# A change to a kernel

A Trainium2 kernel in raw Bass. Each change is traced through the code before it is run; then its result is given, and at the end why.

## The inputs

From the reference program:

~~~python
D_MODEL = 1024
BATCH = 1
SEQ = 512
DEPTH = 1
HG_HEADS = 4
HG_KDIM = 128
HG_VDIM = 128
HG_WIDTH = HG_HEADS * HG_KDIM
HG_CHUNK = 64
ATT_GROUPS = ((128, 1), (512, 4), (2048, 16))
ATT_HEADS_PER_GROUP = 4
ATT_HEAD_DIM = 128
N_ATT_HEADS = ATT_HEADS_PER_GROUP * len(ATT_GROUPS)
ATT_QKV_WIDTH = N_ATT_HEADS * ATT_HEAD_DIM
ATT_WIDTH = ATT_HEADS_PER_GROUP * ATT_HEAD_DIM
ATT_BLOCK = 128
ALIBI_MAX = 8.0
COL_WIDTHS = (HG_WIDTH, HG_WIDTH, HG_HEADS * HG_VDIM, HG_HEADS * HG_VDIM,
              ATT_QKV_WIDTH, ATT_QKV_WIDTH, ATT_QKV_WIDTH, D_MODEL, D_MODEL)
IN_COLS = sum(COL_WIDTHS)
D_FF = 2816
CONV_W = 3
N_MOD = 6
EPS = 1e-6
kernel_name = "hybrid_hgrn2_dilated_attn_convffn_adaln"
_drawn_inputs = setup_inputs
def setup_inputs(seed: int = 0) -> dict:
    key = jax.random.key(seed)
    ks = jax.random.split(key, 18)
    nrm = jax.random.normal
    f32 = jnp.float32
    D = D_MODEL
    return {
        "x": nrm(ks[0], (BATCH, SEQ, D), f32),
        "c": nrm(ks[1], (BATCH, D), f32),
        "w_ada": nrm(ks[2], (DEPTH, D, N_MOD * D), f32) * (0.5 * D ** -0.5),
        "b_ada": nrm(ks[3], (DEPTH, N_MOD * D), f32) * 0.01,
        "g_norm_mix": 1.0 + 0.02 * nrm(ks[4], (DEPTH, D), f32),
        "w_in": nrm(ks[5], (DEPTH, D, IN_COLS), f32) * D ** -0.5,
        "lb_logits": 0.1 * nrm(ks[6], (DEPTH + 1, HG_WIDTH), f32),
        "g_hg_norm": 1.0 + 0.02 * nrm(ks[7], (DEPTH, HG_HEADS, HG_VDIM), f32),
        "w_branch_a": nrm(ks[8], (DEPTH, HG_HEADS * HG_VDIM, D), f32) * (HG_HEADS * HG_VDIM) ** -0.5,
        "w_branch_b": nrm(ks[9], (DEPTH, ATT_WIDTH, D), f32) * ATT_WIDTH ** -0.5,
        "w_out": nrm(ks[10], (DEPTH, D, D), f32) * D ** -0.5,
        "g_norm_ffn": 1.0 + 0.02 * nrm(ks[11], (DEPTH, D), f32),
        "w_up": nrm(ks[12], (DEPTH, D, 2 * D_FF), f32) * D ** -0.5,
        "conv_w": nrm(ks[13], (DEPTH, CONV_W, D_FF), f32) * CONV_W ** -0.5,
        "conv_b": 0.01 * nrm(ks[14], (DEPTH, D_FF), f32),
        "w_down": nrm(ks[15], (DEPTH, D_FF, D), f32) * D_FF ** -0.5,
        "g_final": 1.0 + 0.02 * nrm(ks[16], (D,), f32),
    }
def setup_inputs(seed=0):
    import zlib
    import numpy as np
    out = dict(_drawn_inputs(seed))
    spreads = {}
    factors = {'b_ada': 3.143,
     'g_norm_mix': 4.412,
     'lb_logits': 8.0,
     'g_hg_norm': 7.074,
     'g_norm_ffn': 13.767,
     'conv_b': 39.059,
     'g_final': 8.287}
    for name, (base, spread) in spreads.items():
        noise = np.random.default_rng([zlib.crc32(name.encode()), seed]).standard_normal(out[name].shape)
        drawn = base * np.exp(spread * noise) if base else spread * noise
        out[name] = __import__('jax').numpy.asarray(drawn.astype(out[name].dtype))
    for name, factor in factors.items():
        out[name] = (out[name] * factor).astype(out[name].dtype)
    return out
~~~

## The kernel

This version passes the check below. Parts that the changes do not touch are left out, as marked.

~~~python
from contextlib import ExitStack
import numpy as np
import concourse.bass as bass
from concourse import mybir
F32 = mybir.dt.float32
F32R = mybir.dt.float32r
I8 = mybir.dt.int8
ALU = mybir.AluOpType
ACT = mybir.ActivationFunctionType
AX_X = mybir.AxisListType.X
P = 128
D = 1024
S = 512
KT = D // P
TT = S // P
HEADS = 4
# ... lines 17 to 23 left out
D_FF = 2816
FT = D_FF // P
EPS = 1e-6
# ... lines 27 to 30 left out
U_HQ, U_HF, U_HI = 0, 2, 4
U_PAIR = 6
U_HG = U_PAIR + 3 * PAIRS
U_GA = U_HG + 2
U_GB = U_GA + 4
U_A = U_GB + 4
U_B = U_A + 2
U_OUT = U_B + 2
U_UP = U_OUT + 4
U_DOWN = U_UP + FT
N_UNITS = U_DOWN + FT // 2
C_HG, C_AQ = 3 * HW, 4 * HW
C_AK, C_AV = C_AQ + NG * HW, C_AQ + 2 * NG * HW
# ... lines 44 to 56 stand in the diff
    _n = MOD_FIRST + sum(len(v) for v in MOD_UNITS.values())
    MOD_UNITS[_u] = tuple(range(_n, _n + (2 if _u in MOD_TWICE else 1)))
# ... lines 59 to 64 left out
def plan_banks():
    uses, table, turn = [0] * 8, {}, {"gemm": 0, "small": 0, "rows": 0, "start": 0, "mod1": 0, "fourth": 0, "turn": 0, "out": 0}
# ... lines 67 to 91 left out
    for half in range(2):
# ... lines 93 to 101 left out
def tiles_of(u):
# ... lines 103 to 105 left out
    if U_A <= u < U_OUT:
        return 4
    return 2 if u < U_OUT else 0
def small_products(u):
# ... lines 110 to 116 stand in the diff
    if u == SLOT_UPD:
        names += [("upd", c) for c in range(NCHUNK - 1)]
# ... lines 119 to 152 left out
def layer_kernel(nc, x, c, w_ada, b_ada, g_norm_mix, w_in, lb_logits, g_hg_norm, w_branch_a, w_branch_b, w_out,
                 g_norm_ffn, w_up, conv_w, conv_b, w_down, g_final, out):
    with ExitStack() as ctx:
        BASE = 16512
        def at(name, kb, shape, dt=F32):
            return nc.alloc_sbuf_tensor_at(name, shape, dt, offset=BASE + int(kb * KB))
        raw = [at(f"w_raw{i}", 120 + 8 * i, [P, 2048]) for i in range(2)]
        whi = [at(f"w_hi{i}", 136 + 8 * i, [P, 2048], F32R) for i in range(2)]
# ... lines 161 to 166 left out
        x_in = at("x_in", 0, [P, TT, D])
        xn_in = at("xn_in", 16, [P, TT, D])
# ... lines 169 to 171 left out
        hq = at("hq", 0, [P, HEADS, S])
        hk = at("hk", 8, [P, HEADS, S])
# ... lines 174 to 180 stand in the diff
        kd = at("kd", 8, [P, TT - 1, HW])
        st = at("st", 16, [P, NCHUNK - 1, HW])
# ... lines 183 to 209 left out
        x1 = at("x1", 48, [P, TT, D])
        g1_row = at("g1_row", 72, [P, D])
        g2_row = at("g2_row", 112, [P, D])
# ... lines 213 to 220 left out
        squares = at("squares", 184, [P, TT, D])
        masks = at("masks", 116, [P, LEVELS, 2, P // 2], I8)
        diag = at("diag", 118, [P, S], I8)
# ... lines 224 to 227 left out
        def small(name, cols, rows=P, dt=F32):
# ... lines 229 to 233 left out
        ones = small("ones", P)
        ones_r = small("ones_r", P, dt=F32R)
# ... lines 236 to 254 left out
        ssq = small("ssq", 12)
        ssp = small("ssp", 16)
# ... lines 257 to 267 left out
        def sem(name):
            return ctx.enter_context(nc.semaphore(name))
        full = [sem(f"bank_full{b}") for b in range(8)]
        free = [sem(f"bank_free{b}") for b in range(8)]
        raw_in = [sem(f"raw_in{i}") for i in range(2)]
        hi_done = sem("hi_done")
        share_in = [sem(f"share_in{j}") for j in range(KT // 2)]
# ... lines 275 to 281 stand in the diff
        c_in, vec_in = sem("c_in"), sem("vec_in")
# ... lines 283 to 289 left out
        gf_in = sem("gf_in")
        masks_done = sem("masks_done")
        consts = sem("consts")
        dchain = sem("dve_chain")
# ... lines 294 to 297 left out
        sq_done = sem("sq_done")
# ... lines 299 to 306 left out
        ssp_done = sem("ssp_done")
# ... lines 308 to 313 stand in the diff
        osq_done, rs_done, yfull_done, yahi_done, yalo_done = (
# ... lines 315 to 322 left out
        gate_in = [sem(f"gate_in{w}") for w in range(2)]
# ... lines 324 to 330 stand in the diff
            b, n = BANKS[name]
# ... lines 332 to 334 left out
        def filled(ins, name):
            ins.then_inc(full[BANKS[name][0]], 1)
        def ready(eng, name):
            b, n = BANKS[name]
            eng.wait_ge(full[b], n + 1)
            return bank[b]
        def release(ins, name):
            ins.then_inc(free[BANKS[name][0]], 1)
        def evacuated(eng, name):
            b, n = BANKS[name]
            eng.wait_ge(free[b], n + 1)
# ... lines 346 to 382 left out
        def _(sp):
            def rows(dst, r0, src, n):
                sp.dma_start(dst[r0:r0 + n, :], src).then_inc(vec_in, 16)
            def load_unit(u, src, slot):
                sp.wait_ge(hi_done, u - 1)
                sp.wait_ge(lo_done, u - 1)
                width = src.shape[2]
                sp.dma_start(raw[slot][:, :].rearrange("p (k c) -> p k c", c=width), src).then_inc(raw_in[slot], 16)
# ... lines 391 to 475 left out
        def _(pool):
            n_chain = [0]
            def link(ins):
                n_chain[0] += 1
                ins.then_inc(pchain, 1)
                pool.wait_ge(pchain, n_chain[0])
# ... lines 482 to 514 left out
            def low_h(k):
                pool.wait_ge(h_hi_done, k + 1)
                pool.tensor_tensor(h_lo[:, k, :], h_part(k), h_hi[:, k, :].bitcast(F32),
                                   ALU.subtract).then_inc(h_lo_done[k], 1)
            def low_h2(half, k):
                pool.wait_ge(h2_hi_done, half * KT + k + 1)
                pool.tensor_tensor(h_lo[:, k, HALF[half]], h2_part(half, k), h_hi[:, k, HALF[half]].bitcast(F32),
                                   ALU.subtract).then_inc(h2_lo_done[half][1], 1)
# ... lines 523 to 526 left out
            def low_part(u, slot):
                pool.wait_ge(hi_done, u + 1)
# ... lines 529 to 533 left out
            pool.wait_ge(sq_done, TT)
            inverse_root(0, TT)
            def low_share(j, u):
# ... lines 537 to 539 left out
                else:
                    pool.wait_ge(hi_done, u + 1)
                pool.tensor_tensor(wlo[u][:, cols], raw[u][:, cols], whi[u][:, cols].bitcast(F32),
                                   ALU.subtract).then_inc(lo_share if j < KT // 2 - 1 else lo_done, 1)
# ... lines 544 to 569 left out
            low_part(U_UP + 1, 1)
            with pool.Fori(0, (N_UNITS - U_UP) // 2 - 1) as i:
                low_part(2 * i + U_UP + 2, 0)
                low_part(2 * i + U_UP + 3, 1)
            low_part(N_UNITS - 1, 0)
            pool.wait_ge(gf_in, 16)
            def final_weight(t, half):
                cols = slice(512 * half, 512 * half + 512)
                pool.wait_ge(x2_done, 2 * t + half + 1)
# ... lines 579 to 610 stand in the diff
                    else:
                        act.wait_ge(out_used, c + 1)
                elif u > 2:
                    ready(act, ("g", u - 2, tiles_of(u - 2) - 1))
                    if u == 3:
                        act.wait_ge(hi_done, 3)
                high_part(u % 2, 16 * (u // 2 + 1))
            b = ready(act, "cT")
            act.activation(csig[:, :], b[:, 0:KT], ACT.Sigmoid).then_inc(csig_done, 1)
            def first_h(j):
                act.wait_ge(mod1_done, j + 1)
                for k in (2 * j, 2 * j + 1):
# ... lines 623 to 628 left out
                    act.activation(h_hi[:, k, :], h_part(k), ACT.Copy).then_inc(h_hi_done, 1)
            def high_share(j, u):
                cols = slice(512 * j, 512 * j + 512)
                act.activation(whi[u][:, cols], raw[u][:, cols],
                               ACT.Copy).then_inc(hi_share if j < KT // 2 - 1 else hi_done, 1)
            act.wait_ge(consts, 1)
            evacuated(act, "cT")
            for t in range(TT):
                act.wait_ge(x_in_s[t], 16)
                act.activation(squares[:, t, :], x_in[:, t, :], ACT.Square, accum_out=ssq[:, t:t + 1]).then_inc(sq_done, 1)
            act.wait_ge(rstd_done, 1)
            for t in range(TT - 1):
                act.activation(xn_in[:, t, :], x_in[:, t, :], ACT.Copy, scale=rstd[:, t:t + 1]).then_inc(xn_done[0], 1)
# ... lines 642 to 649 left out
            def small_results(u):
                if u in (SLOT_HVT + 1, SLOT_HVT + 2):
                    for t in range(2 * (u - SLOT_HVT) - 2, 2 * (u - SLOT_HVT)):
                        b = ready(act, ("hvT", t))
                        release(act.activation(hv[:, t, :], b[:, :], ACT.Copy), ("hvT", t))
# ... lines 655 to 660 stand in the diff
                    act.wait_ge(kdif_done, 1)
                    act.activation(dec[:, :, :], dec[:, :, :], ACT.Exp).then_inc(ke_done, 1)
                if u == SLOT_O + 1:
                    for h in range(HEADS):
                        b = ready(act, ("o", h))
                        src, dst = (a.rearrange("p (pr two tok) -> p pr two tok", two=2, tok=P)
                                    for a in (b[:, :], o_sb[:, h, :]))
                        act.activation(dst[:, :, 0, :], src[:, :, 0, :], ACT.Copy)
                        release(act.activation(dst[:, :, 1, :], src[:, :, 1, ::-1], ACT.Copy), ("o", h))
                    for h in range(HEADS):
                        act.wait_ge(osq_done, h + 1)
                        act.activation(sq_hi[:, h, :], o_sq[:, h, :], ACT.Copy).then_inc(sqhi_done, 1)
# ... lines 673 to 676 left out
                if u == SLOT_SS + 2:
                    for h in range(HEADS):
                        evacuated(act, ("ss", h))
                        act.activation(o_rs[:, h, :], o_rs[:, h, :], ACT.Exp, scale=-0.5).then_inc(rs_done, 1)
# ... lines 681 to 690 left out
                if u == SLOT_KDT:
# ... lines 692 to 694 left out
                    act.activation(dec[:, :, :], hp[:, :, :], ACT.Exp).then_inc(eg_done, 1)
# ... lines 696 to 703 left out
                if SLOT_BC < u <= SLOT_BC + HEADS:
                    h = u - SLOT_BC - 1
                    act.wait_ge(ybfull_done, h + 1)
                    act.activation(yb_hi[:, h, :], og[:, 0, h, :], ACT.Copy).then_inc(ybhi_done, 1)
# ... lines 708 to 717 left out
            def softmax_exp(p):
                g, h0, _ = pair(p)
                for hh in range(2):
                    act.wait_ge(nmax_done, 2 * p + hh + 1)
                    at_ = 0
                    for q in range(TT):
                        n = sum(b[0] == q for b in blocks_of(p)) * P
                        col = (g * TT + q) * HEADS + h0 + hh
# ... lines 726 to 744 left out
            def evacuate(u):
# ... lines 746 to 766 left out
                elif U_HG <= u < U_GA:
# ... lines 768 to 773 left out
                    for t in range(2):
                        h = 2 * (u - U_HG) + t
                        act.wait_ge(yfull_done, h + 1)
                        act.activation(ya_hi[:, h, :], yh[:, h, :], ACT.Copy).then_inc(yahi_done, 1)
                elif U_GA <= u < U_A:
                    dst, u0 = (sga, U_GA) if u < U_GB else (sgb, U_GB)
# ... lines 780 to 784 left out
                elif U_B <= u < U_OUT:
                    if u == U_B:
                        act.wait_ge(yblo_done, HEADS)
                    for t in range(4):
                        f = 4 * (u - U_B) + t
                        act.wait_ge(mfull_done, f + 1)
                        act.activation(m_hi[:, f, :], sgb[:, f, :], ACT.Copy).then_inc(mhi_done, 1)
# ... lines 792 to 806 left out
            def row_square(c, t):
                cols = slice(512 * c, 512 * c + 512)
                evacuated(act, ("out", c, t))
                act.activation(xn_ffn[:, t, cols], x1[:, t, cols], ACT.Square,
                               accum_out=ssp[:, 4 * t + c:4 * t + c + 1]).then_inc(ssp_done, 1)
            def xn_again(t, cols):
                act.wait_ge(rstd_done, 2 + t)
                act.activation(xn_ffn[:, t, cols], x1[:, t, cols], ACT.Copy,
                               scale=rstd[:, TT + t:TT + t + 1]).then_inc(xn2_done[t], 1)
            def high_pair(half, j):
                k = 2 * j
                act.wait_ge(h2_tmp_done, half * KT // 2 + j + 1)
                act.activation(h_hi[:, k, HALF[half]], h2_part(half, k), ACT.Copy).then_inc(h2_hi_done, 1)
# ... lines 820 to 825 left out
                evacuated(act, ("xT2", half, j))
                act.activation(h_hi[:, k, HALF[half]], h2_part(half, k), ACT.Copy).then_inc(h2_hi_done, 1)
            for u in range(U_UP):
                if u >= 2:
                    unit_high(u + 1)
                small_results(u)
                evacuate(u)
            high_part(1, 8 * (U_UP + 2))
# ... lines 834 to 851 stand in the diff
                    act.activation(gelu[:, t, :], conv[:, t, :], ACT.Gelu_apprx_tanh).then_inc(gelu_done, 1)
                for t in range(2):
                    bk, n = BANKS[f"val{t}"]
# ... lines 855 to 867 stand in the diff
                act.activation(x1[:, t, cols], xg[:, t, cols], ACT.Copy,
                               scale=rstd[:, 2 * TT + t:2 * TT + t + 1]).then_inc(landed, 1)
# ... lines 870 to 885 stand in the diff
                return pe.matmul(o, lhsT, rhs, start=start, stop=stop, **kw)
# ... lines 887 to 891 left out
            filled(transpose(b[:, 0:KT], c_rows[:, :]), "cT")
# ... lines 893 to 944 left out
            def first_two_tiles(u, width):
                slot = 2 if u == 2 else u % 2
# ... lines 947 to 1008 left out
            def scores(p):
                for hh in range(2):
                    for j in range(score_banks(p)):
# ... lines 1012 to 1016 left out
                        col = 0
                        for q, k, n in runs:
                            ins = mm(b[:, col:col + n * P], qa[:, hh, q * P:(q + 1) * P], ka[:, hh, k * P:(k + n) * P])
                            col += n * P
                        filled(ins, ("S", p, hh, j))
            def small(u):
                if u in (SLOT_HVT, SLOT_HVT + 1):
                    for h in range(HEADS):
                        evacuated(pe, ("g", U_HI + h // 2, h % 2))
                    for t in range(2 * (u - SLOT_HVT), 2 * (u - SLOT_HVT) + 2):
                        b = claim(pe, ("hvT", t))
# ... lines 1028 to 1046 stand in the diff
                    z = zz[j % 2]
                    for i in range(2):
                        b = claim(pe, ("lev", j, i))
                        for n in range(4):
                            h, t = 2 * i + n // 2, 2 * (n % 2)
                            ins = mm(b[:, n * P:(n + 1) * P], z[:, h, t * P:(t + 1) * P], z[:, h, (t + 1) * P:(t + 2) * P])
                        filled(ins, ("lev", j, i))
# ... lines 1054 to 1062 left out
                if u == SLOT_O:
# ... lines 1064 to 1067 left out
                    for h in range(HEADS):
                        b = claim(pe, ("o", h))
                        for t in range(TT):
                            tok = slice(t * P, (t + 1) * P)
                            mm(b[:, tok], hv[:, t, h * P:(h + 1) * P], scT[:, h, tok], start=t == 0, stop=False,
                               skip_group_check=True)
                        for c in range(1, NCHUNK):
                            tok = slice(c * P, (c + 1) * P)
# ... lines 1076 to 1085 left out
                for p in range(PAIRS):
# ... lines 1087 to 1101 left out
                    if u == s + 1:
                        for hh in range(2):
# ... lines 1104 to 1106 left out
                            for n in range(n_blocks):
                                j, col = block_bank(p, n)
# ... lines 1109 to 1111 left out
                    if u == s + 2:
# ... lines 1113 to 1118 left out
                        for hh in range(2):
# ... lines 1120 to 1123 left out
                            for n, (q, k) in enumerate(blocks):
                                first = n == 0 or blocks[n - 1][0] != q
                                last = n == len(blocks) - 1 or blocks[n + 1][0] != q
# ... lines 1127 to 1136 left out
                if u in (SLOT_STAT, SLOT_STAT + 1):
                    name, src = (("mT", nmax), ("sT", ssum))[u - SLOT_STAT]
                    for g in range(NG):
                        b = claim(pe, (name, g))
                        for q in range(TT):
                            col = (g * TT + q) * HEADS
# ... lines 1143 to 1205 left out
            def first_values():
                hi, lo = (w[1][:, :].rearrange("p (k c) -> p k c", c=256) for w in (whi, wlo))
                pe.wait_ge(hi_done, U_UP + 2)
# ... lines 1209 to 1215 left out
                pe.wait_ge(lo_done, U_UP + 2)
# ... lines 1217 to 1230 left out
            first_values()
# ... lines 1232 to 1242 stand in the diff
                            claim(pe, ("y", t, half))
                        for kk in range(2):
                            k = 2 * i + kk
                            ins = three_passes(bank[2 * t + half][:, :], [a[:, k, tok] for a in (act_hi, act_lo)],
# ... lines 1247 to 1254 stand in the diff
            def link(ins):
                n_chain[0] += 1
                ins.then_inc(dchain, 1)
                dve.wait_ge(dchain, n_chain[0])
            tt, ts, stt = dve.tensor_tensor, dve.tensor_scalar, dve.scalar_tensor_tensor
            b = ready(dve, "cT")
            dve.wait_ge(csig_done, 1)
            release(tt(csilu[:, :], csig[:, :], b[:, 0:KT], ALU.mult), "cT")
            evacuated(dve, "cT")
            n_part = [0, 0]
            def partial_sums(unit, sums):
                for k in range(KT):
                    dst = sums if k % 2 == 0 else unit[:, 1, :]
# ... lines 1268 to 1277 left out
                tt(sums, sums, unit[:, 1, :], ALU.add).then_inc(part_done, 1)
            def pair_sums(j):
# ... lines 1280 to 1284 left out
                for k in range(KT):
# ... lines 1286 to 1292 left out
                    else:
                        stt(part[:, j % 2, :], ada[j][:, k, :], sc, acc, ALU.mult, ALU.add).then_inc(pair_done, 1)
# ... lines 1295 to 1306 left out
            def low_h(k):
                dve.wait_ge(h_hi_done, k + 1)
                tt(h_lo[:, k, :], h_part(k), h_hi[:, k, :].bitcast(F32), ALU.subtract).then_inc(h_lo_done[k], 1)
            def low_h2(half, k):
                dve.wait_ge(h2_hi_done, half * KT + k + 1)
                tt(h_lo[:, k, HALF[half]], h2_part(half, k), h_hi[:, k, HALF[half]].bitcast(F32),
                   ALU.subtract).then_inc(h2_lo_done[half][0], 1)
# ... lines 1314 to 1316 left out
            ts(xn_in[:, t, :], x_in[:, t, :], rstd[:, t:t + 1], None, ALU.mult).then_inc(xn_done[1], 1)
            for j in range(KT // 2):
                pair_sums(j)
                if j == 0:
# ... lines 1321 to 1323 left out
                    tt(lbd[:, :], vec[:, LB:LB + 4], vec[:, LB + 4:LB + 8], ALU.subtract).then_inc(lbd_done, 1)
# ... lines 1325 to 1329 left out
            dve.wait_ge(raw_in[0], 16)
            dve.tensor_copy(whi[2][:, :], raw[2][:, :]).then_inc(hi_done, 1)
            dve.wait_ge(lb_done, 1)
            link(ts(oml[:, :], lb[:, :], -1.0, 1.0, ALU.mult, ALU.add))
            def make_h2(half, k):
                b = ready(dve, ("xT2", half, k // 2))
                if k >= 4:
                    h2_low_wait(dve, half, k - 4)
# ... lines 1338 to 1343 stand in the diff
                    tt(dist2[:, :], dist2[:, :], dist1[:, :], ALU.add)
                if u == 0:
                    dve.memset(scT[:, :, :], 0.0)
                if u - 2 in MOD_UNITS:
# ... lines 1348 to 1350 left out
                    cols = slice(2 * units[0], 2 * units[0] + n)
                    turned_sums = b[:, 0:n * P].rearrange("p (c q) -> p c q", q=P)
                    release(dve.tensor_reduce(mod[:, cols], turned_sums, AX_X, ALU.add), ("mod2", u - 2))
                    evacuated(dve, ("mod2", u - 2))
                    tt(mod[:, cols], mod[:, cols], vec[:, cols], ALU.add).then_inc(mod2_done, 1)
                if u == max(MOD_UNITS) + 2:
                    dve.wait_ge(mod2_done, len(MOD_UNITS))
# ... lines 1358 to 1371 stand in the diff
                    dc = dec[:, :, :].rearrange("p h (c t) -> p (h c) t", t=CHUNK)
                    tt(dc, pc[:, :, CHUNK - 1:CHUNK].broadcast_to([P, HEADS * NCHUNK, CHUNK]), pc, ALU.subtract).then_inc(kdif_done, 1)
                if u == SLOT_KDT + 1:
                    dve.wait_ge(kdec_done, 1)
                    for t in range(TT - 1):
                        b = ready(dve, ("kdT", t))
# ... lines 1378 to 1384 stand in the diff
                        tt(o_sq[:, h, :], o_sb[:, h, :], o_sb[:, h, :], ALU.mult).then_inc(osq_done, 1)
                    for h in range(HEADS):
                        dve.wait_ge(sqhi_done, h + 1)
                        tt(sq_lo[:, h, :], o_sq[:, h, :], sq_hi[:, h, :].bitcast(F32), ALU.subtract).then_inc(sqlo_done, 1)
# ... lines 1389 to 1425 left out
            def level_scores(j):
                half = 1 << j
                dve.wait_ge(masks_done, j + 1)
                for i in range(2):
                    b = ready(dve, ("lev", j, i))
                    src = b[:, :].rearrange("p (n blk pos tok) -> p n blk pos tok", n=4, pos=2, tok=half)
                    for a in range(2):
                        dst = in_blocks(tiles_by_parity(scT[:, 2 * i:2 * i + 2, :], a), half)[:, :, :, 1 - a, :]
# ... lines 1434 to 1451 left out
            def level_products(j):
                half = 1 << j
                dve.wait_ge(e_done, j + 1)
                for pos, src in ((1, hq), (0, hk)):
                    for a in range(2):
                        z, s, d = (in_blocks(tiles_by_parity(t, n), half)
                                   for t, n in ((zz[j % 2], pos), (src, a), (dec, a)))
                        dst = z[:, :, ::-1, 1 - pos, ::-1] if a else z[:, :, :, pos, :]
# ... lines 1460 to 1479 left out
            def softmax_max(p, hh):
# ... lines 1481 to 1485 left out
                pr = prob[:, hh, :]
# ... lines 1487 to 1499 left out
                else:
                    dist = dist1 if g == 1 else dist2
                    b = ready(dve, ("S", p, hh, 0))
                    for i in range(TT):
                        tok = slice(i * P, (i + 1) * P)
# ... lines 1505 to 1510 left out
                ts(nmax[:, cols], mx[:, 4 * hh:4 * hh + 4], -SCALE, None, ALU.mult).then_inc(nmax_done, 1)
# ... lines 1512 to 1529 left out
            def merge_groups(h):
# ... lines 1531 to 1535 left out
                tt(og[:, 0, h, :], og[:, 0, h, :], og[:, 2, h, :], ALU.add).then_inc(ybfull_done, 1)
                dve.wait_ge(ybhi_done, h + 1)
                tt(yb_lo[:, h, :], og[:, 0, h, :], yb_hi[:, h, :].bitcast(F32), ALU.subtract).then_inc(yblo_done, 1)
# ... lines 1539 to 1545 left out
            def evacuate(u):
                if u < U_HF:
                    for t in range(2):
# ... lines 1549 to 1551 left out
                        release(tt(hq[:, h, :], b[:, :], dec[:, h, :], ALU.mult), ("g", u, t))
                elif u < U_HI:
                    for t in range(2):
# ... lines 1555 to 1563 stand in the diff
                        b = ready(dve, ("g", u, t))
                        src, dst = (a.rearrange("p (pr two tok) -> p pr two tok", two=2, tok=P)
                                    for a in (b[:, :], hv_features[:, h, :]))
                        dve.tensor_copy(dst[:, :, 0, :], src[:, :, 0, :])
                        release(dve.tensor_copy(dst[:, :, 1, ::-1], src[:, :, 1, :]), ("g", u, t))
                elif u < U_HG:
# ... lines 1570 to 1583 left out
                elif u < U_GA:
# ... lines 1585 to 1591 left out
                    for t in range(2):
                        h = 2 * (u - U_HG) + t
                        dve.wait_ge(yahi_done, h + 1)
                        tt(ya_lo[:, h, :], yh[:, h, :], ya_hi[:, h, :].bitcast(F32), ALU.subtract).then_inc(yalo_done, 1)
# ... lines 1596 to 1604 left out
                elif U_B <= u < U_OUT:
                    for t in range(4):
# ... lines 1607 to 1610 left out
                        tt(sgb[:, f, :], sgb[:, f, :], sga[:, f, :], ALU.add).then_inc(mfull_done, 1)
# ... lines 1612 to 1633 left out
            def merged_low(f):
                dve.wait_ge(mhi_done, f + 1)
                tt(m_lo[:, f, :], sgb[:, f, :], m_hi[:, f, :].bitcast(F32), ALU.subtract).then_inc(mlo_done, 1)
            def mean_square(t):
                dve.wait_ge(ssp_done, TT + t + 1)
                stt(ssq[:, TT + t:TT + t + 1], ssp[:, 4 * t + 1:4 * t + 2], 1.0 / D, mean0[:, t:t + 1], ALU.mult,
                    ALU.add).then_inc(ssq_done, 1)
            def xn_again(t, cols):
                dve.wait_ge(rstd_done, 2 + t)
                ts(xn_ffn[:, t, cols], x1[:, t, cols], rstd[:, TT + t:TT + t + 1], None, ALU.mult).then_inc(xn2_done[t], 1)
# ... lines 1644 to 1669 left out
            for u in range(U_UP):
# ... lines 1671 to 1677 left out
                if u == SLOT_KDT:
                    dve.wait_ge(eg_done, 1)
                    for a in range(2):
                        ins = tt(turned_dst(zz[0], a), tiles_by_parity(hq, a), tiles_by_parity(dec, a), ALU.mult)
                    link(ins)
                if u == SLOT_SS + 2:
                    for h in range(HEADS):
# ... lines 1685 to 1698 stand in the diff
                    tt_ = conv[:, t, 1:S]
                    stt(tt_, bank[bk][:, 0:S - 1], CW[:, bass.ds(2 * i + (FT + t), 1)], tt_, ALU.mult,
                        ALU.add).then_inc(tap_done, 1)
                    dve.wait_ge(tap_done, 2 * i + t + 1)
                    tt_ = conv[:, t, 2:S]
                    stt(tt_, bank[bk][:, 0:S - 2], CW[:, bass.ds(2 * i + t, 1)], tt_, ALU.mult,
                        ALU.add).then_inc(free[bk], 1)
                for t in range(2):
                    bk, n = BANKS[f"val{t}"]
                    dve.wait_ge(full[bk], i + (n + 1))
                    dve.wait_ge(gelu_done, 2 * i + t + 1)
                    tt(gelu[:, t, :], gelu[:, t, :], bank[bk][:, :], ALU.mult).then_inc(free[bk], 1)
                for t in range(2):
                    dve.wait_ge(ahi_done, 2 * i + t + 1)
# ... lines 1713 to 1737 stand in the diff
                stt(x1[:, t, cols], x1[:, t, cols], rstd[:, 2 * TT + t:2 * TT + t + 1], gf_row[:, cols], ALU.mult,
                    ALU.mult).then_inc(y_last[t, half], 1)
            for t in range(TT):
# ... lines 1741 to 1752 stand in the diff
def kernel(**inputs):
    import concourse.bacc as _bacc
# ... lines 1755 to 1766 left out
~~~

## The check

Each version is built for the chip and then run in the instruction-level simulator with its race detector on. The run must end, and the outputs must be finite and agree with the reference within bounds. A version can fail by a data race, a semaphore race, a deadlock, NaN or inf, wrong values, a read of memory that it has not written, or a refusal by the build. The simulator fills memory that was never written with NaN and refuses most reads of bytes that still belong to an earlier tile.

## Change 1, to the kernel above

~~~diff
--- before.py
+++ after.py
@@ -44,13 +44,14 @@
 C_GATES = C_AQ + 3 * NG * HW
 LEVELS = 7
 SLOT_DIAG = 4
+SLOT_DIAG_SUM = 5
 SLOT_LEVEL = 6
 SLOT_HVT = 6
 SLOT_KDT, SLOT_UPD, SLOT_O, SLOT_SS = 13, 14, 15, 16
 SLOT_STAT = U_PAIR + 3 * PAIRS + 2
 SLOT_BC = SLOT_STAT + 3
 MOD_FIRST = 8
-OUT_HALVES = ((1, 0), (1, 1), (2, 0), (2, 1), (3, 0), (3, 1))
+OUT_HALVES = ((1, 0), (1, 1), (2, 1), (2, 0), (3, 0), (3, 1))
 MOD_SLOT, MOD_TWICE = 17, (19, 20, 22, 23, 26)
 MOD_UNITS = {}
 for _u in range(MOD_SLOT, MOD_SLOT + 11):
@@ -110,7 +111,7 @@
     names = []
     if u in (SLOT_HVT, SLOT_HVT + 1):
         names += [("hvT", 2 * (u - SLOT_HVT) + t) for t in range(2)]
-    if u == SLOT_DIAG:
+    if u == SLOT_DIAG_SUM:
         names += [("diag", h) for h in range(HEADS)]
     if SLOT_LEVEL <= u < SLOT_LEVEL + LEVELS:
         names += [("lev", u - SLOT_LEVEL, i) for i in range(2)]
@@ -174,7 +175,9 @@
         hp = at("hp", 16, [P, HEADS, S])
         hv = at("hv", 24, [P, TT, HW])
         hv_features = at("hv_features", 104, [P, HEADS, S])
-        hk_turned = at("hk_turned", 96, [P, HEADS, 2, P])
+        qk = at("qk", 76, [P, HEADS, S])
+        qk_hi = at("qk_hi", 64, [P, HEADS, S], F32R)
+        qk_lo = at("qk_lo", 84, [P, HEADS, S], F32R)
         dec = at("dec", 32, [P, HEADS, S])
         zz = [at("z0", 40, [P, HEADS, S]), at("z1", 48, [P, HEADS, S])]
         scT = at("scT", 56, [P, HEADS, S])
@@ -275,7 +278,6 @@
         hi_share, lo_share = sem("hi_share"), sem("lo_share")
         lo_done = sem("lo_done")
         down_used = sem("down_used")
-        gated_down = sem("gated_down")
         out_used = sem("out_weights_used")
         x_in_s = [sem(f"x_landed{t}") for t in range(TT)]
         x_again = sem("x_again")
@@ -308,6 +310,7 @@
         ssq_done = sem("ssq_done")
         sig_done = sem("sig_done")
         f_done, logf_done = sem("f_done"), sem("logf_done")
+        qk_done, qkhi_done, qklo_done = sem("qk_done"), sem("qkhi_done"), sem("qklo_done")
         d1_done, e_done, z_done, p_done = sem("d1_done"), sem("e_done"), sem("z_done"), sem("p_done")
         eg_done, kdif_done, ke_done, kdec_done = sem("eg_done"), sem("kdif_done"), sem("ke_done"), sem("kdec_done")
         sqhi_done, sqlo_done = sem("sqhi_done"), sem("sqlo_done")
@@ -324,7 +327,7 @@
         conv0_done, tap_done, gelu_done, ahi_done, alo_done = (
             sem("conv0_done"), sem("tap_done"), sem("gelu_done"), sem("ahi_done"), sem("alo_done"))
         xg_done = sem("xg_done")
-        mean_last, root_last = sem("mean_last"), sem("root_last")
+        root_last = sem("root_last")
         y_last = {(t, half): sem(f"y_tile{t}_half{half}") for t, half in OUT_HALVES}
         x2_done, y_done, out_done = sem("x2_done"), sem("y_done"), sem("out_done")
         def claim(eng, name):
@@ -579,32 +582,30 @@
                 pool.tensor_tensor(xg[:, t, cols], x1[:, t, cols], gf_row[:, cols], ALU.mult).then_inc(xg_done, 1)
             def last_root(t):
                 col = slice(2 * TT + t, 2 * TT + t + 1)
-                if t < TT - 2:
-                    pool.wait_ge(sq_done, TT + 2 * t + 2)
-                    link(pool.tensor_tensor(ssq[:, col], ssp[:, 2 * t:2 * t + 1], ssp[:, 2 * t + 1:2 * t + 2], ALU.add))
-                    link(pool.tensor_scalar(ssq[:, col], ssq[:, col], 1.0 / D, EPS, ALU.mult, ALU.add))
-                else:
-                    pool.wait_ge(mean_last, t - (TT - 2) + 1)
+                pool.wait_ge(sq_done, TT + 2 * t + 1)
+                link(pool.tensor_scalar(ssq[:, col], ssp[:, 2 * t:2 * t + 1], 1.0, EPS, ALU.mult, ALU.add))
+                pool.wait_ge(sq_done, TT + 2 * t + 2)
+                link(pool.tensor_tensor(ssq[:, col], ssq[:, col], ssp[:, 2 * t + 1:2 * t + 2], ALU.add))
                 pool.tensor_tensor(rstd[:, col], ssq[:, col], mhalf[:, 0:1], ALU.pow).then_inc(root_last, 1)
             final_weight(0, 0)
             final_weight(0, 1)
             last_root(0)
+            final_weight(1, 0)
+            final_weight(1, 1)
             last_root(1)
             final_weight(2, 0)
-            final_weight(2, 1)
+            last_root(2)
             final_weight(3, 0)
-            last_root(2)
             last_root(3)
         @block.scalar
         def _(act):
             def high_part(slot, landed):
                 act.wait_ge(raw_in[slot], landed - 16)
                 act.activation(whi[slot][:, :], raw[slot][:, :], ACT.Copy).then_inc(hi_done, 1)
-            def high_down(i):
-                act.wait_ge(gated_down, i + 1)
-                act.activation(whi[i % 2][:, :], raw[i % 2][:, :], ACT.Copy).then_inc(hi_done, 1)
             def unit_high(u):
-                if u >= U_OUT + 2:
+                if u > U_DOWN + 1:
+                    act.wait_ge(down_used, u - 1 - U_DOWN)
+                elif u >= U_OUT + 2:
                     c, kh = divmod(u - 2 - U_OUT, 2)
                     if kh:
                         ready(act, ("out", c, TT - 1))
@@ -655,6 +656,9 @@
                 if u == SLOT_DIAG:
                     act.wait_ge(f_done, HEADS)
                     act.activation(hp[:, :, :], hp[:, :, :], ACT.Ln).then_inc(logf_done, 1)
+                    for h in range(HEADS):
+                        act.wait_ge(qk_done, h + 1)
+                        act.activation(qk_hi[:, h, :], qk[:, h, :], ACT.Copy).then_inc(qkhi_done, 1)
                 if SLOT_LEVEL <= u < SLOT_LEVEL + LEVELS:
                     level_exp(u - SLOT_LEVEL)
                 if u == SLOT_KDT:
@@ -834,18 +838,14 @@
             for j in range(KT // 2):
                 high_pair(1, j)
             CW = convc[:, :]
-            def next_up(slot, i):
-                high_part(slot, 8 * (U_UP + 4) + 16 * i)
-            def first_down(slot, i):
-                high_down(slot)
-            def up_results(i, high):
+            with act.Fori(0, FT // 2) as i:
                 for t in range(2):
                     bk, n = BANKS[f"gate{t}"]
                     act.wait_ge(full[bk], i + (n + 1))
                     act.activation(conv[:, t, :], bank[bk][:, :], ACT.Identity,
                                    scale=CW[:, bass.ds(2 * i + (2 * FT + t), 1)],
                                    bias=CW[:, bass.ds(2 * i + (3 * FT + t), 1)]).then_inc(conv0_done, 1)
-                high(0, i)
+                high_part(0, 8 * (U_UP + 4) + 16 * i)
                 for t in range(2):
                     bk, n = BANKS[f"gate{t}"]
                     act.wait_ge(free[bk], i + (n + 1))
@@ -855,13 +855,9 @@
                     act.wait_ge(free[bk], i + (n + 1))
                     act.activation(act_hi[:, bass.ds(2 * i + t, 1), :].rearrange("p a s -> p (a s)"), gelu[:, t, :],
                                    ACT.Copy).then_inc(ahi_done, 1)
-                high(1, i)
-            with act.Fori(0, FT // 2 - 1) as i:
-                up_results(i, next_up)
-            up_results(FT // 2 - 1, first_down)
-            for i in range(2, FT // 2):
-                act.wait_ge(down_used, i - 1)
-                high_down(i)
+                high_part(1, 8 * (U_UP + 4) + 16 * i)
+            for u in range(U_DOWN + 2, N_UNITS):
+                unit_high(u)
             def scaled_out(t, cols, landed, weighted):
                 act.wait_ge(xg_done, weighted)
                 act.wait_ge(root_last, t + 1)
@@ -870,16 +866,20 @@
             def square(t, half):
                 act.wait_ge(x2_done, 2 * t + half + 1)
                 cols = slice(512 * half, 512 * half + 512)
-                act.activation(squares[:, t, cols], x1[:, t, cols], ACT.Square,
+                act.activation(squares[:, t, cols], x1[:, t, cols], ACT.Square, scale=D ** -0.5,
                                accum_out=ssp[:, 2 * t + half:2 * t + half + 1]).then_inc(sq_done, 1)
-            for t in range(TT):
-                for half in range(2):
-                    square(t, half)
-                if t == 1:
-                    scaled_out(0, slice(0, D), y_done, 2)
-            for half in range(2):
-                scaled_out(2, slice(512 * half, 512 * half + 512), y_last[2, half], 3 + half)
-            scaled_out(3, slice(0, 512), y_last[3, 0], 5)
+            for t, half in ((0, 0), (0, 1), (1, 0)):
+                square(t, half)
+            scaled_out(0, slice(0, D), y_done, 2)
+            square(1, 1)
+            square(2, 0)
+            scaled_out(1, slice(0, 512), y_last[1, 0], 3)
+            square(2, 1)
+            scaled_out(1, slice(512, D), y_last[1, 1], 4)
+            square(3, 0)
+            square(3, 1)
+            scaled_out(2, slice(0, 512), y_last[2, 0], 5)
+            scaled_out(3, slice(0, 512), y_last[3, 0], 6)
         @block.tensor
         def _(pe):
             def mm(o, lhsT, rhs, start=True, stop=True, **kw):
@@ -1028,19 +1028,13 @@
                         for h in range(HEADS):
                             ins = transpose(b[:, h * P:(h + 1) * P], hv_features[:, h, t * P:(t + 1) * P])
                         filled(ins, ("hvT", t))
-                if u == SLOT_DIAG:
-                    for t in range(4):
-                        evacuated(pe, ("g", U_HQ + t // 2, t % 2))
-                    pe.wait_ge(f_done, HEADS)
+                if u == SLOT_DIAG_SUM:
                     for h in range(HEADS):
                         b = claim(pe, ("diag", h))
-                        for t in range(TT):
-                            tok = slice(t * P, (t + 1) * P)
-                            if t % 2:
-                                ins = mm(b[:, tok], hk_turned[:, h, t // 2, :], hq[:, h, tok][:, ::-1])
-                            else:
-                                ins = mm(b[:, tok], hk[:, h, tok], hq[:, h, tok])
-                        filled(ins, ("diag", h))
+                        pe.wait_ge(qkhi_done, h + 1)
+                        mm(b[:, :], ones_r[:, :], qk_hi[:, h, :], True, False)
+                        pe.wait_ge(qklo_done, h + 1)
+                        filled(mm(b[:, :], ones_r[:, :], qk_lo[:, h, :], False, True), ("diag", h))
                 if SLOT_LEVEL <= u < SLOT_LEVEL + LEVELS:
                     j = u - SLOT_LEVEL
                     pe.wait_ge(z_done, j + 1)
@@ -1232,11 +1226,11 @@
             with pe.Fori(0, FT // 2 - 1) as i:
                 up_tiles("gate", 0, i + 1)
                 up_tiles("val", 1, i + 1)
-            for i in range(FT // 2):
+            def down_tiles(i, tiles):
                 u = U_DOWN + i
                 parts = unit_parts(u, u % 2, 1024)
                 pe.wait_ge(alo_done, 2 * i + 2)
-                for t in range(TT):
+                for t in tiles:
                     tok = slice(t * P, (t + 1) * P)
                     for half in range(2):
                         if i == 0:
@@ -1247,8 +1241,12 @@
                                                [w[:, kk, half * 512:half * 512 + 512] for w in parts], k, FT - 1)
                         if i == FT // 2 - 1:
                             filled(ins, ("y", t, half))
-                if i < FT // 2 - 1:
-                    ins.then_inc(down_used, 1)
+                return ins
+            for i in range(FT // 2 - 2):
+                down_tiles(i, range(TT)).then_inc(down_used, 1)
+            for tiles in ((0, 1), (2, 3)):
+                for i in (FT // 2 - 2, FT // 2 - 1):
+                    down_tiles(i, tiles)
         @block.vector
         def _(dve):
             n_chain = [0]
@@ -1338,6 +1336,12 @@
                 ts(h2_part(half, k), b[:, 0:256], a2[:, k:k + 1], mod[:, 24 + k:25 + k], ALU.mult, ALU.add).then_inc(h2_tmp_done, 1)
             def small_results(u):
                 if u == SLOT_DIAG:
+                    for h in range(HEADS):
+                        q, kk, dst = (a[:, h, :].rearrange("p (pr two tok) -> p pr two tok", two=2, tok=P)
+                                      for a in (hq, hk, qk))
+                        tt(dst[:, :, 0, :], q[:, :, 0, :], kk[:, :, 0, :], ALU.mult)
+                        tt(dst[:, :, 1, ::-1], q[:, :, 1, :], kk[:, :, 1, :], ALU.mult).then_inc(qk_done, 1)
+                    dve.tensor_copy(ones_r[:, :], ones[:, :])
                     dve.wait_ge(consts, 2)
                     link(ts(dint[:, :], dint[:, :], 3, None, ALU.bitwise_and))
                     link(ts(dist2[:, :], dint[:, :], FAR, None, ALU.mult))
@@ -1358,14 +1362,18 @@
                     stt(a2[:, :], mod[:, 32:40], 1.0, vec[:, G_FFN:G_FFN + 8], ALU.add, ALU.mult)
                     link(ts(gp[:, 0:8], mod[:, 16:24], 1.0, None, ALU.add))
                     ts(gp[:, 8:16], mod[:, 40:48], 1.0, None, ALU.add).then_inc(gp_done, 1)
-                if u == SLOT_DIAG + 1:
+                if u == SLOT_DIAG_SUM:
                     for h in range(HEADS):
-                        b = ready(dve, ("diag", h))
-                        release(dve.copy_predicated(scT[:, h, :], diag[:, :], b[:, :]), ("diag", h))
+                        dve.wait_ge(qkhi_done, h + 1)
+                        tt(qk_lo[:, h, :], qk[:, h, :], qk_hi[:, h, :].bitcast(F32), ALU.subtract).then_inc(qklo_done, 1)
                 if SLOT_LEVEL < u <= SLOT_LEVEL + LEVELS:
                     level_scores(u - SLOT_LEVEL - 1)
                 if SLOT_LEVEL <= u < SLOT_LEVEL + LEVELS:
                     level_sums(u - SLOT_LEVEL)
+                if u == SLOT_DIAG_SUM + 1:
+                    for h in range(HEADS):
+                        b = ready(dve, ("diag", h))
+                        release(dve.copy_predicated(scT[:, h, :], diag[:, :], b[:, :]), ("diag", h))
                 if u == SLOT_KDT:
                     dve.wait_ge(p_done, LEVELS)
                     pc = hp[:, :, :].rearrange("p h (c t) -> p (h c) t", t=CHUNK)
@@ -1378,7 +1386,6 @@
                         release(dve.tensor_copy(kd[:, t, :], b[:, :]), ("kdT", t))
                 if u == SLOT_UPD + 1:
                     states()
-                    dve.tensor_copy(ones_r[:, :], ones[:, :])
                 if u == SLOT_O + 1:
                     for h in range(HEADS):
                         evacuated(dve, ("o", h))
@@ -1555,9 +1562,7 @@
                         h = 2 * (u - U_HF) + t
                         evacuated(dve, ("g", u, t))
                         link(ts(hp[:, h, :], dec[:, h, :], oml[:, h:h + 1], lb[:, h:h + 1], ALU.mult, ALU.add))
-                        ts(hk[:, h, :], hp[:, h, :], -1.0, 1.0, ALU.mult, ALU.add)
-                        odd = hp[:, h, :].rearrange("p (pr two tok) -> p pr two tok", two=2, tok=P)[:, :, 1, ::-1]
-                        ts(hk_turned[:, h, :, :], odd, -1.0, 1.0, ALU.mult, ALU.add).then_inc(f_done, 1)
+                        ts(hk[:, h, :], hp[:, h, :], -1.0, 1.0, ALU.mult, ALU.add).then_inc(f_done, 1)
                 elif u < U_PAIR:
                     for t in range(2):
                         h = 2 * (u - U_HI) + t
@@ -1685,14 +1690,7 @@
                         dve.wait_ge(rs_done, h + 1)
                         stt(yh[:, h, :], o_sb[:, h, :], vec[:, G_HG + h:G_HG + h + 1], o_rs[:, h, :], ALU.mult, ALU.mult)
             CW = convc[:, :]
-            def gate_down(i):
-                u = U_DOWN + i
-                dve.wait_ge(raw_in[u % 2], 16 * (u // 2))
-                rows = raw[u % 2][:, :].rearrange("p (k c) -> p k c", c=D)
-                tt(rows, rows, g2_row[:, :].unsqueeze(1).broadcast_to([P, 2, D]), ALU.mult).then_inc(gated_down, 1)
-            def up_results(i, last):
-                if last:
-                    gate_down(0)
+            with dve.Fori(0, FT // 2) as i:
                 for t in range(2):
                     dve.wait_ge(conv0_done, 2 * i + t + 1)
                     bk = BANKS[f"gate{t}"][0]
@@ -1713,25 +1711,8 @@
                     hi = act_hi[:, bass.ds(2 * i + t, 1), :].rearrange("p a s -> p (a s)")
                     lo = act_lo[:, bass.ds(2 * i + t, 1), :].rearrange("p a s -> p (a s)")
                     tt(lo, gelu[:, t, :], hi.bitcast(F32), ALU.subtract).then_inc(alo_done, 1)
+            dve.wait_ge(gf_in, 16)
             dve.wait_ge(gate_in[1], 16)
-            with dve.Fori(0, FT // 2 - 1) as i:
-                up_results(i, False)
-            up_results(FT // 2 - 1, True)
-            for i in range(1, FT // 2):
-                gate_down(i)
-            dve.wait_ge(gf_in, 16)
-            def mean(t):
-                first_mean(t)
-                full_mean(t)
-            def first_mean(t):
-                col = 2 * TT + t
-                dve.wait_ge(sq_done, TT + 2 * t + 1)
-                link(ts(ssq[:, col:col + 1], ssp[:, 2 * t:2 * t + 1], 1.0 / D, EPS, ALU.mult, ALU.add))
-            def full_mean(t):
-                col = 2 * TT + t
-                dve.wait_ge(sq_done, TT + 2 * t + 2)
-                stt(ssq[:, col:col + 1], ssp[:, 2 * t + 1:2 * t + 2], 1.0 / D, ssq[:, col:col + 1], ALU.mult,
-                    ALU.add).then_inc(mean_last, 1)
             def weighted_out(t, half):
                 cols = slice(512 * half, 512 * half + 512)
                 dve.wait_ge(root_last, t + 1)
@@ -1741,12 +1722,10 @@
                 for half in range(2):
                     cols = slice(512 * half, 512 * half + 512)
                     b = ready(dve, ("y", t, half))
+                    link(tt(b[:, :], b[:, :], g2_row[:, cols], ALU.mult))
                     tt(x1[:, t, cols], x1[:, t, cols], b[:, :], ALU.add).then_inc(x2_done, 1)
-                    if t == 2:
-                        weighted_out(1, half)
-            mean(TT - 2)
-            mean(TT - 1)
-            weighted_out(TT - 1, 1)
+            weighted_out(2, 1)
+            weighted_out(3, 1)
 _INS = ["x", "c", "w_ada", "b_ada", "g_norm_mix", "w_in", "lb_logits", "g_hg_norm", "w_branch_a", "w_branch_b",
         "w_out", "g_norm_ffn", "w_up", "conv_w", "conv_b", "w_down", "g_final"]
 _OUT = ((1, 512, 1024), "float32")
~~~

### Trace

1. Hunks in order.
- Constants: `SLOT_DIAG_SUM = 5`; `OUT_HALVES` swaps (2,0) and (2,1).
- `small_products`: the four `diag` banks move from unit 4 to unit 5.
- SBUF: `hk_turned` goes; `qk` (76 to 84 KB), `qk_hi` (64 to 72) and `qk_lo` (84 to 92) arrive.
- Semaphores: `gated_down` and `mean_last` go; `qk_done`, `qkhi_done` and `qklo_done` arrive.
- Pool: `last_root` computes every mean; `final_weight` now covers (0,0), (0,1), (1,0), (1,1), (2,0), (3,0).
- ACT: `unit_high` serves the down units; the up loop is one Fori of 11; the squares are scaled; the tail is reordered.
- PE: the diagonal becomes a ones-product; the last two down units run in two tile passes.
- DVE: `qk`, an earlier `ones_r` copy, `qk_lo`, a later diagonal store, no weight gating, g2 applied in PSUM, a shorter tail.

2. Unit numbers. `ATT_GROUPS` has three groups of four heads, so six pairs fit the schedule, although the `PAIRS` line is left out. Then U_HG=24, U_OUT=38, U_UP=42, U_DOWN=64, N_UNITS=75.

3. Does the ACT up loop convert the right units? `high_part(0, 8 * (U_UP + 4) + 16 * i)` waits for raw_in[0] at 352+16i. At i=0 this is unit 44 (16·22), at i=5 unit 54 (432), at i=10 unit 64 (512). Slot 1 takes 45, 55 and 65. The removed `first_down` also converted units 64 and 65, so none is lost. The gate and value `full` waits before each conversion show that PE has read the old slot.

4. Down units. `range(U_DOWN + 2, N_UNITS)` gives 66 to 74. `act.wait_ge(down_used, u - 1 - U_DOWN)` asks for 1 at unit 66, 5 at 70 and 9 at 74. PE increments for i=0..8, nine times. Unit 74 reuses slot 0, whose last user was unit 72, i=8. Slot 1 for unit 73 asks for 8, covering unit 71. The raw waits, 16·(u//2), match the loads. Pool's `low_part` waits `hi_done`, so the low slot is behind the same release.

5. Two-pass ending. The order is i=9 then 10 on tiles 0,1, then i=9 then 10 on tiles 2,3. Each bank 2t+half gets k=18..21 in order, and `filled` fires only at i=10. Units 73 and 74 sit in different slots and no later conversion overwrites them. Repeated `alo_done` waits are monotone. PE writes banks 4 to 7 while DVE drains 0 to 3, so no bank collides.

6. Removing `gate_down`: is g2 still applied once? Column scaling commutes with the product. `link(tt(b[:, :], b[:, :], g2_row[:, cols], ALU.mult))` has one PSUM input, a 4-byte PSUM output and a completion wait before the add. `gate_in[1]` is awaited before the output loop. The printed placement, 112 to 116 KB, ends where `masks` begins. The placement and load of `gf_row` are left out.

7. Means. `scale=D ** -0.5` inside Square gives x²/D, so Pool's `1.0, EPS` plus the second half is the mean plus EPS. ACT issues squares in (t,half) order, so `sq_done` TT+2t+1 and TT+2t+2 name the right columns. Both Pool writes of `ssq` are linked before the power.

8. Could the tail deadlock? Pool `xg_done` counts are (0,0)=1, (0,1)=2, (1,0)=3, (1,1)=4, (2,0)=5, (3,0)=6; the ACT calls ask for 2, 3, 4, 5, 6. ACT does three squares, then needs root 1, which needs only (0,0) and (0,1). `square(1,1)` precedes the first need of root 2; `square(2,1)` and both t=3 squares precede the need of root 3. DVE makes all eight `x2_done` before any `weighted_out`. Every wait is met.

9. Do output writes destroy something still read? ACT overwrites x1 after `xg_done` and the root, which follows the squares. DVE's (2,1) and (3,1) wait for roots 3 and 4, hence for those squares. Each of the six `y_last` keys has one producer: ACT four, DVE two. The `xg` address is left out.

10. Diagonal values. Even tiles give q·k straight; odd tiles write through `::-1`, matching the former reversed pair. Ones-columns sum over features onto every partition and `diag` selects one entry. High and low passes, with start and stop flags True/False then False/True, keep accuracy.

11. Handshakes: DVE `qk_done`, ACT `qkhi_done`, DVE `qklo_done`, PE. No circle: ACT's conversion stands at unit 4, DVE's subtraction at 5, the store at 6. The bank plan and PE both use `SLOT_DIAG_SUM`.

12. Is `hk` complete when DVE multiplies it? Writes of heads 0 to 2 precede a later linked `hp` write. Head 3 carries only `f_done`, and no printed DVE wait takes it. The Trainium skill's VectorE text warns that the drain does not make same-engine read-after-write safe without a semaphore, yet measures one intervening DVE operation as removing the staleness. Six multiplies, heads 0 to 2, stand between. The unit loop's opening is left out, so a wait there is possible; a strict detector could object.

13. Is `ones_r` written before PE reads it? DVE copies it after the fourth `qk_done`; PE's first product waits only `qkhi_done` 1, caused by the first. That chain alone does not order the copy. A release of unit 4's banks by DVE comes after the copy, so a PE claim on such a bank would close it. The bank plan and PE's unit order are left out, so this stays open. PE's second product per head waits `qklo_done`, issued behind the copy.

14. Space. `qk_hi` ends at 72, where `g1_row` starts; `qk` starts at 76, where it ends; `scT` ends at 64. Other tenants of 64 to 92 KB are left out.

15. Weighing. The ending, counts, arithmetic and tail close on printed lines. The riskiest new access is PE's read of `ones_r`, followed by DVE's read of `hk`; either would be a data race, but neither is established, since a bank claim on a unit-4 release may order the first and six intervening operations separate the second. The forecast is a pass, with a data race as the main alternative.

Verdict before the run: it passes the check (chance of passing: 64 in 100).

### Result

The version failed with a data race.

~~~text
RaceCondition: Single-core race (core 0)
READ(hk_69) without proper synchronization with prior op WRITE(hk_69) which is DVE instruction #67, but this READ is only synchronized with DVE instructions through #66.
Prior Instruction I-5586 : DVE TensorScalarPtr wait:S[dve_chain]>=34 out=[dt.float32@hk_69_set+1536:[[2048, 128], [1, 512]]] in=[dt.float32@hp_70_set+1536:[[2048, 128], [1, 512]], -1, 1] op0=AluOpType.mult reverse0=False op1=AluOpType.add reverse1=False apply_transpose=False is_tensor_scalar_addr=False is_scalar_tensor_tensor=False is_tensor_tensor_scan=False negate_second_output=False  update:S[f_done]++1
Current Instruction I-5593 : DVE TensorTensor out=[dt.float32@qk_73_set+1536:[[2048, 128], [256, 2], [1, 128]]] in=[dt.float32@hq_68_set+1536:[[2048, 128], [256, 2], [1, 128]], dt.float32@hk_69_set+1536:[[2048, 128], [256, 2], [1, 128]]] op=AluOpType.mult 
~~~

## Trying a fix

Step 12 found this: I-5593's `qk` multiply reads `hk_69` head 3 (offset 1536) from write #67, while waits reach only #66. DVE must wait for `f_done` at HEADS. Step 13's `ones_r` copy needs issue before the first `qk_done`, which PE's wait reaches through ACT.

~~~diff
--- before.py
+++ after.py
@@ -1337,4 +1337,6 @@
             def small_results(u):
                 if u == SLOT_DIAG:
+                    dve.wait_ge(f_done, HEADS)
+                    dve.tensor_copy(ones_r[:, :], ones[:, :])
                     for h in range(HEADS):
                         q, kk, dst = (a[:, h, :].rearrange("p (pr two tok) -> p pr two tok", two=2, tok=P)
@@ -1342,5 +1344,4 @@
                         tt(dst[:, :, 0, :], q[:, :, 0, :], kk[:, :, 0, :], ALU.mult)
                         tt(dst[:, :, 1, ::-1], q[:, :, 1, :], kk[:, :, 1, :], ALU.mult).then_inc(qk_done, 1)
-                    dve.tensor_copy(ones_r[:, :], ones[:, :])
                     dve.wait_ge(consts, 2)
                     link(ts(dint[:, :], dint[:, :], 3, None, ALU.bitwise_and))
~~~

The fourth `f_done` increment comes from the named write, so the wait covers head 3, and DVE has already issued it, so no deadlock arises. The moved copy precedes every `qk_done`, which closes PE's read of `ones_r`. It keeps its place relative to the `consts` wait, so whether `ones` is ordered rests on left-out lines. Other tenants of 64 to 92 KB may hide a second race. A pass is somewhat more likely than not. Chance of passing: 72 in 100.

The patched version passed the check.

The pass confirms that the wait for the fourth `f_done` orders the named pair; the patched version was not run on a chip. The patch cures the fault and keeps the whole change. The moved `ones_r` copy was not tested alone, so "needs issue before the first `qk_done`" is not proven: step 13 left open a claim on a unit-4 bank, in left-out lines, that may already have ordered it.

## Why change 1 failed

The rule comes from the message: program order on DVE does not synchronize a read with an earlier write, and a wait covers only work up to the instruction whose increment it counts. The Trainium skill's VectorE page agrees for read-after-write, though it measures one intervening operation as removing the staleness. Before the change, the readers of `hk` in this product stood on PE behind `pe.wait_ge(f_done, HEADS)`.

The trace in hindsight. Step 12 found the exact pair and allowed that "a strict detector could object", but step 15 still forecast a pass. Forecasting a pass on six intervening multiplies assumed that a chip measurement of staleness would also satisfy the race detector, which counts waits and not distance. The printed code showed the gap: each head's `link` is on the `hp` write, ahead of the `hk` write, so no printed link stands between the fourth `hk` write and the new read. The removed PE block held a wait for all of `f_done`; the new DVE reader received no counterpart.

Step 15 ranked `ones_r` as the riskier access. The message does not name it, and the patched version moves that copy ahead of every `qk_done`, so its pass does not tell whether the old place was at fault.

The unit counts, `down_used` values and tail orders in steps 2 to 9 recount correctly. Step 3 misnames one wait: for the value banks ACT waits `free[bk]`, not `full`; DVE raises it only after its own `full` wait, so the step's conclusion stands. Step 5 calls the repeated `alo_done` waits monotone, but they ask for 20, 22, 20 and 22; this is harmless, because the count itself only rises.

To carry over. When a change moves a read from another engine onto the engine that wrote the data, look for a wait that counts the increment of the last write or of a later compute instruction on that engine, or for an explicit drain between the two; a link on an earlier instruction and some operations in between do not satisfy the race detector.
